# A change to a kernel

A Trainium2 kernel in Tile. Each change is traced through the code before it is run; then its result is given, and at the end why.

## The inputs

From the reference program:

~~~python
D_MODEL = 1024
BATCH = 1
SEQ = 1024
DEPTH = 1
D_MIX = D_MODEL
ATT_WIDTH = D_MIX // 2
SSD_WIDTH = D_MIX - ATT_WIDTH
HEAD_DIM = 64
N_Q_HEADS = ATT_WIDTH // HEAD_DIM
N_KV_HEADS = 2
Q_PER_KV = N_Q_HEADS // N_KV_HEADS
ROPE_AXIS_DIM = HEAD_DIM // 2
ROPE_THETA = 10000.0
Q_BLOCK = 128
GRID_W = 64
SSD_HEAD_DIM = 64
SSD_HEADS = SSD_WIDTH // SSD_HEAD_DIM
SSD_GROUPS = 2
HEADS_PER_GROUP = SSD_HEADS // SSD_GROUPS
D_STATE = 128
CONV_WIDTH = 5
CONV_CH = SSD_WIDTH + 2 * SSD_GROUPS * D_STATE
CHUNK = 128
N_DIRS = 2
D_FF = 2816
PLE_DIM = 256
N_NORMS = 4
ALPHA = (2.0 * DEPTH) ** 0.25
BETA = (8.0 * DEPTH) ** -0.25
SPLIT_SIZES = [N_Q_HEADS * HEAD_DIM, N_KV_HEADS * HEAD_DIM, N_KV_HEADS * HEAD_DIM,
               SSD_WIDTH, SSD_WIDTH, SSD_GROUPS * D_STATE, SSD_GROUPS * D_STATE,
               N_DIRS * SSD_HEADS]
IN_PROJ_WIDTH = sum(SPLIT_SIZES)
SPLIT_POINTS = [int(v) for v in np.cumsum(SPLIT_SIZES)[:-1]]
LN_EPS = 1e-5
RMS_EPS = 1e-6
~~~

The reference program's inputs, by name, type and shape:

~~~text
x: float32 [1, 1024, 1024]
p: float32 [1, 1, 1024, 256]
ln_g: float32 [1, 4, 1024]
ln_b: float32 [1, 4, 1024]
ffn1_w_in: float32 [1, 1024, 5632]
ffn1_w_out: float32 [1, 2816, 1024]
w_in: float32 [1, 1024, 2320]
q_norm: float32 [1, 64]
k_norm: float32 [1, 64]
conv_w: float32 [1, 5, 1024]
conv_b: float32 [1, 1024]
dt_bias: float32 [1, 2, 8]
a_log: float32 [1, 2, 8]
d_skip: float32 [1, 8]
ssd_norm: float32 [1, 512]
w_out: float32 [1, 1024, 1024]
ffn2_w_in: float32 [1, 1024, 5632]
ffn2_w_out: float32 [1, 2816, 1024]
ple_w: float32 [1, 256, 1024]
ple_gate_w: float32 [1, 1024, 1024]
ple_gate_b: float32 [1, 1024]
~~~

## The kernel

This version passes the check below. Parts that the changes do not touch are left out, as marked.

~~~python
import math
from contextlib import ExitStack, contextmanager
import numpy as np
import concourse.bass as bass
import concourse.tile as tile
from concourse import mybir
F32 = mybir.dt.float32
F32R = mybir.dt.float32r
BF16 = mybir.dt.bfloat16
AF = mybir.ActivationFunctionType
ALU = mybir.AluOpType
AX = mybir.AxisListType
PSUM = bass.MemoryType.PSUM
DRAM = bass.MemoryType.DRAM
P = 128
S = 1024
D = 1024
NT = S // P
KD = D // P
DFF = 2816
NF = DFF // P
GRP = 2
HD = 64
NQ = 8
NKV = 2
SSDH = 8
ALPHA = 2.0 ** 0.25
LN_EPS = 1e-5
RMS_EPS = 1e-6
NEG = -1e30
class Layer:
    def __init__(self, ctx, tc, I, out):
        self.ctx, self.tc, self.nc, self.I, self.out = ctx, tc, tc.nc, I, out
        self.const = ctx.enter_context(tc.tile_pool(name="const", bufs=1))
        self.big = ctx.enter_context(tc.tile_pool(name="big", bufs=2, space=PSUM))
        self.sm = ctx.enter_context(tc.tile_pool(name="sm", bufs=4, space=PSUM))
        self.dram = ctx.enter_context(tc.tile_pool(name="dram", bufs=1, space=DRAM))
        self.small = ctx.enter_context(tc.tile_pool(name="small", bufs=4))
        self.xp = ctx.enter_context(tc.tile_pool(name="xp", bufs=1))
        nc = self.nc
        self.ident = self.const.tile([P, P], F32, name="ident")
        nc.sync.dma_start(out=self.ident, in_=I["ident"])
        self.mhalf = self.const.tile([P, 16], F32, name="mhalf")
        nc.gpsimd.memset(self.mhalf, -0.5)
        self.pend = []
    def psb(self):
        return self.big.tile([P, 1024], F32, name="big")
    def pss(self):
        return self.sm.tile([P, 512], F32, name="sm")
    @contextmanager
    def in_order(self, *engines):
        cur = self.nc.cur_bb
        traced = cur.bb.instructions
        last = traced[-1]
        yield
        assert self.nc.cur_bb is cur
        start = next(k for k in reversed(range(len(traced))) if traced[k] is last) + 1
        dep = mybir.DependencyInfo(mybir.DependencyClass.NoSync, mybir.DependencyReason.DATA)
        before = {}
        for i in traced[start:]:
            if i.engine in engines:
                if i.engine in before:
                    self.tc.add_manual_dep(i, before[i.engine].name, dep, reason="in_order")
                before[i.engine] = i
    def lo(self, out, full, hi):
        self.nc.vector.tensor_tensor(out=out, in0=full, in1=hi.bitcast(F32), op=ALU.subtract)
    def open_ring(self, ctx, n):
        self.ring = ctx.enter_context(self.tc.tile_pool(name="ring", bufs=n, side="right"))
    def open_raw(self, ctx, n):
        self.rp = ctx.enter_context(self.tc.tile_pool(name="rawp", bufs=n, side="right"))
    def raw(self, src, n=1024):
        r = self.rp.tile([P, 1024], F32, name="raw")
        self.nc.sync.dma_start(out=r[:, :n], in_=src)
        return r
    def split(self, src, n=512, pool=None):
        b = (pool or self.ring).tile([P, 2, 512], F32R, name="blk")
        self.nc.scalar.copy(out=b[:, 0, :n], in_=src)
        self.lo(b[:, 1, :n], src, b[:, 0, :n])
        return b
    def wload(self, src, pool=None):
        r = self.raw(src)
        return [self.split(r[:, i * 512:(i + 1) * 512], pool=pool) for i in range(2)]
    def mm3(self, ps, pairs):
        n = 3 * len(pairs)
        i = 0
        for (ah, al), (bh, bl) in pairs:
            for a, b in ((ah, bl), (al, bh), (ah, bh)):
                self.nc.tensor.matmul(ps, lhsT=a, rhs=b, start=(i == 0), stop=(i == n - 1))
                i += 1
    def newton(self, r, v, n):
        V = self.nc.vector
        t = self.small.tile([P, 16], F32, name="rs_t")[:, :n]
        V.tensor_tensor(out=t, in0=r, in1=r, op=ALU.mult)
        V.tensor_tensor(out=t, in0=t, in1=v, op=ALU.mult)
        V.tensor_scalar(out=t, in0=t, scalar1=-0.5, scalar2=1.5, op0=ALU.mult, op1=ALU.add)
        V.tensor_tensor(out=r, in0=r, in1=t, op=ALU.mult)
    def rsqrt(self, out, v, n):
        self.nc.gpsimd.tensor_tensor(out=out, in0=v, in1=self.mhalf[:, :n], op=ALU.pow)
        self.newton(out, v, n)
    def new_xT(self):
        return [[self.xp.tile([P, KD, 512], F32R, name=f"x{'hl'[j]}{h}") for j in range(2)] for h in range(2)]
    def load_ln(self, ctx, i, pool=None):
        nc = self.nc
        pool = pool or ctx.enter_context(self.tc.tile_pool(name=f"lnp{i}", bufs=1))
        g = pool.tile([P, D], F32, name="ln_g")
        b = pool.tile([P, D], F32, name="ln_b")
        nc.sync.dma_start(out=g, in_=self.I["ln_g"][i:i + 1, :].broadcast_to([P, D]))
        nc.sync.dma_start(out=b, in_=self.I["ln_b"][i:i + 1, :].broadcast_to([P, D]))
        return g, b
    def ln_stats(self, a):
        nc = self.nc
        st = self.small.tile([P, 2, 6], F32, name="ln_st")
        for i in range(2):
            nc.vector.bn_stats(st[:, i], a[:, i * 512:(i + 1) * 512])
        mv = self.small.tile([P, 2], F32, name="ln_mv")
        nc.vector.bn_aggr(mv, st)
        v = self.small.tile([P, 1], F32, name="ln_v")
        nc.vector.tensor_scalar(out=v, in0=mv[:, 1:2], scalar1=LN_EPS / ALPHA ** 2, scalar2=None, op0=ALU.add)
        r = self.small.tile([P, 1], F32, name="ln_r")
        nc.gpsimd.tensor_tensor(out=r, in0=v, in1=self.mhalf[:, :1], op=ALU.pow)
        return a, mv, v, r
    def ln_apply(self, a, mv, v, r, gb):
        nc = self.nc
        self.newton(r, v, 1)
        nb = self.small.tile([P, 1], F32, name="ln_nb")
        nc.vector.scalar_tensor_tensor(out=nb, in0=mv[:, 0:1], scalar=-1.0, in1=r, op0=ALU.mult, op1=ALU.mult)
        nc.scalar.activation(out=a, in_=a, func=AF.Identity, bias=nb, scale=r)
        nc.vector.tensor_tensor(out=a, in0=a, in1=gb[0], op=ALU.mult)
        nc.gpsimd.tensor_tensor(out=a, in0=a, in1=gb[1], op=ALU.add)
    def ln_last(self, a, mv, v, r, gb, out):
        nc = self.nc
        self.newton(r, v, 1)
        nb = self.small.tile([P, 1], F32, name="ln_nb")
# ... lines 134 to 143 left out
    def to_xT(self, a, xT, t):
        nc = self.nc
        ps = self.psb().rearrange("p (k t) -> p k t", t=P)
        for k in range(KD):
            nc.tensor.transpose(out=ps[:, k], in_=a[:, k * P:(k + 1) * P], identity=self.ident)
        h, c = t // 4, (t % 4) * P
        hi = xT[h][0][:, :, c:c + P]
        nc.scalar.copy(out=hi, in_=ps)
        self.lo(xT[h][1][:, :, c:c + P], ps, hi)
    def pop(self, n=1):
        for _ in range(n):
            if self.pend:
                self.pend.pop(0)()
    def new_xS(self, ctx):
        pool = ctx.enter_context(self.tc.tile_pool(name="xE", bufs=1))
        x = self.new_xT()
        e = [[pool.tile([P, 4, 512], F32R, name=f"xE{i}{'hl'[j]}") for j in range(2)] for i in range(3)]
        lo, hi = slice(0, 4), slice(4, 8)
        X = {"B11": [v[:, lo] for v in x[0]], "B21": [v[:, hi] for v in x[0]],
             "T1": [v[:, lo] for v in x[1]], "B22": [v[:, hi] for v in x[1]]}
        for i in range(3):
            X[f"T{i + 2}"] = [v[:, :] for v in e[i]]
        return x, X
    def put(self, X, name, k, c, src):
        hi, lo = X[name]
        self.nc.scalar.copy(out=hi[:, k, c], in_=src)
        self.lo(lo[:, k, c], src, hi[:, k, c])
    def xS_sums(self, X, k, c, b12, b22, b11, b21, tmp):
        V, G = self.nc.vector, self.nc.gpsimd
        t1, t2, t3 = (tmp.tile(list(b12.shape), F32, name=f"xt{i}") for i in range(3))
        V.tensor_tensor(out=t3, in0=b22, in1=b12, op=ALU.subtract)
# ... lines 175 to 179 left out
        V.tensor_tensor(out=t2, in0=b22, in1=t1, op=ALU.subtract)
# ... lines 181 to 186 left out
    def to_xS(self, a, x, X, t, tmp):
# ... lines 188 to 191 left out
        for k in range(KD):
            nc.tensor.transpose(out=ps[:, k], in_=a[:, k * P:(k + 1) * P], identity=self.ident)
        c = slice((t % 4) * P, (t % 4 + 1) * P)
        k = slice(0, 4)
        b12 = tmp.tile([P, 4, P], F32, name="xb12")
# ... lines 197 to 199 left out
    def product(self, w, x):
        ps = self.pss()
        wv = w.rearrange("p l (k c) -> p l k c", c=P)
        self.mm3(ps, [((wv[:, 0, k], wv[:, 1, k]), (x[0][:, k], x[1][:, k])) for k in range(4)])
        return ps
    def ffn_h(self, X, wi, tmp, hD):
        nc = self.nc
        V, G, A = nc.vector, nc.gpsimd, nc.scalar
        def half(name):
            return tmp.tile([P, 512], F32, name=name)
        def first(f):
            g, u = self.raw(wi[f, 0]), self.raw(wi[f, 1])
            a11, a12, a21, a22 = g[:, :512], g[:, 512:], u[:, :512], u[:, 512:]
            p1 = half("p1")
            A.copy(out=p1, in_=self.product(self.split(a11), X["B11"]))
            sg = tmp.tile([P, S], F32, name="sg")
            V.tensor_tensor(out=sg[:, :512], in0=p1, in1=self.product(self.split(a12), X["B21"]), op=ALU.add)
            return a11, a12, a21, a22, p1, sg
# ... lines 218 to 243 left out
    def ffn_out(self, t, hs, ws, acc):
        ps = self.psb()
        c = slice((t % 4) * P, (t % 4 + 1) * P)
        for n in range(2):
            self.mm3(ps[:, n * 512:(n + 1) * 512], [((h[t // 4][:, 0, c], h[t // 4][:, 1, c]), (w[n][:, 0], w[n][:, 1])) for h, w in zip(hs, ws)])
        self.nc.vector.scalar_tensor_tensor(out=acc[t], in0=ps, scalar=0.5 / ALPHA, in1=acc[t], op0=ALU.mult, op1=ALU.add)
    def ffn_y(self, hD, wo, acc, lnp, other, after=None, mid=None):
# ... lines 251 to 279 left out
                        def apply(t=t, stats=stats):
                            self.ln_apply(*stats, lnp)
                            if after:
                                after(t)
# ... lines 284 to 287 left out
    def ple(self, tmp):
        nc, I = self.nc, self.I
        self.eD = self.dram.tile([NT, P, D], F32, name="eD")
        pT = [self.wload(I["pT"][:, k]) for k in range(2)]
        we = [self.wload(I["we"][n]) for n in range(2)]
        for t in range(NT):
# ... lines 294 to 297 left out
            e = tmp.tile([P, D], F32, name="sg")
            nc.scalar.copy(out=e, in_=ps)
            nc.sync.dma_start(out=self.eD[t], in_=e)
    def in_proj(self, c, xT):
        nc, tc, I = self.nc, self.tc, self.I
        vpool = c.enter_context(tc.tile_pool(name="qkv", bufs=1))
        V = vpool.tile([P, NT, NKV, 2, HD], F32R, name="V")
        pool = c.enter_context(tc.tile_pool(name="qk", bufs=1))
        K = pool.tile([P, NKV, 2, S], F32R, name="K")
        Q = pool.tile([P, NQ, S], F32R, name="Q")
        self.qkv = (Q, K, V)
        const = self.const
        self.dt = const.tile([P, NT, 16], F32, name="dt")
        with ExitStack() as c2:
            self.qkv_part(c2, xT)
        with ExitStack() as c2:
            self.xn_pool, wk = (c2.enter_context(tc.tile_pool(name=n, bufs=2)) for n in ("xturn", "xwork"))
            prep = self.ssd_prep(c2.enter_context(tc.tile_pool(name="prep", bufs=1)))
            self.xbc_part(c2, wk, xT, prep)
    def bcast(self, pool, name, key, n):
        t = pool.tile([P, n], F32, name=name)
        self.nc.sync.dma_start(out=t, in_=self.I[key].broadcast_to([P, n]))
        return t
    def kv_weights(self, part):
        if part == 0:
            self.wkv = []
        for k in ((0,), (3, 6))[part]:
            n = min(3, KD - k)
            r = self.raw(self.I["wkv"][:, k * 272:(k + n) * 272], n * 272)
            self.wkv += [self.split(r[:, i * 272:(i + 1) * 272], 272) for i in range(n)]
    def kv(self, t, xT):
        h, cc = t // 4, slice((t % 4) * P, (t % 4 + 1) * P)
        ps = self.pss()
        prs = []
        for k in range(KD):
            w = self.wkv[k][:, :, :272]
            prs.append(((xT[h][0][:, k, cc], xT[h][1][:, k, cc]), (w[:, 0], w[:, 1])))
        self.mm3(ps[:, :272], prs)
        return ps
    def q_weights(self):
        self.wq = [b for i in range(4) for b in self.wload(self.I["wq"][i])]
    def qq(self, t, xT):
        h, cc = t // 4, slice((t % 4) * P, (t % 4 + 1) * P)
        ps = self.pss()
        prs = []
        for k in range(KD):
            w = self.wq[k]
            prs.append(((xT[h][0][:, k, cc], xT[h][1][:, k, cc]), (w[:, 0], w[:, 1])))
        self.mm3(ps, prs)
        return ps
    def qkv_part(self, c, xT):
        nc, tc, I = self.nc, self.tc, self.I
        Q, K, V = self.qkv
        tabs = c.enter_context(tc.tile_pool(name="tabs", bufs=1))
        wk = c.enter_context(tc.tile_pool(name="qwork", bufs=2))
        cs = tabs.tile([P, NT, HD], F32, name="cs")
        sn = tabs.tile([P, NT, HD], F32, name="sn")
        nc.sync.dma_start(out=cs, in_=I["cs"])
        nc.sync.dma_start(out=sn, in_=I["sn"])
        dtb = self.bcast(tabs, "dtb", "dt_bias", 16)
        T = {}
        def tables(nm, scale):
            w = self.bcast(tabs, f"w_{nm}", f"{nm}n", HD)
            ws = self.bcast(tabs, f"ws_{nm}", f"{nm}ns", HD)
            T1 = tabs.tile([P, NT, HD], F32, name="T1")
            T2 = tabs.tile([P, NT, HD], F32, name="T2")
            for t_, a, b in ((T1, cs, w), (T2, sn, ws)):
                nc.vector.scalar_tensor_tensor(out=t_, in0=a, scalar=scale, in1=b.unsqueeze(1).broadcast_to([P, NT, HD]), op0=ALU.mult, op1=ALU.mult)
            T[nm] = (T1, T2)
        def norm(ps, nh):
            v = ps.rearrange("p (h d) -> p h d", d=HD)
            sq = wk.tile([P, nh, HD], F32, name="sq")
            nc.scalar.activation(out=sq, in_=v, func=AF.Square)
            ss = self.small.tile([P, 16], F32, name="ss")[:, :nh]
            nc.vector.reduce_sum(ss, sq, axis=AX.X)
            nc.vector.tensor_scalar(out=ss, in0=ss, scalar1=1.0 / HD, scalar2=RMS_EPS, op0=ALU.mult, op1=ALU.add)
            r = self.small.tile([P, 16], F32, name="qr")[:, :nh]
            nc.gpsimd.tensor_tensor(out=r, in0=ss, in1=self.mhalf[:, :nh], op=ALU.pow)
            return v, nh, sq, ss, r
        def rope(v, nh, m, ss, r, nm, t):
            self.newton(r, ss, nh)
            qn = wk.tile([P, nh, HD], F32, name="qn")
            nc.vector.tensor_tensor(out=qn, in0=v, in1=r.unsqueeze(2).broadcast_to([P, nh, HD]), op=ALU.mult)
            T1, T2 = (x[:, t] for x in T[nm])
            H2 = HD // 2
            for a in range(2):
                o = slice(a * H2, (a + 1) * H2)
                i = slice((1 - a) * H2, (2 - a) * H2)
                nc.vector.tensor_tensor(out=m[:, :, o], in0=qn[:, :, i], in1=T2[:, o].unsqueeze(1).broadcast_to([P, nh, H2]), op=ALU.mult)
            nc.vector.tensor_tensor(out=qn, in0=qn, in1=T1.unsqueeze(1).broadcast_to([P, nh, HD]), op=ALU.mult)
            nc.vector.tensor_tensor(out=qn, in0=qn, in1=m, op=ALU.add)
            return qn
        NK = NKV * HD
        late = []
        def kv_front(t, ps):
            nc.vector.tensor_tensor(out=self.dt[:, t], in0=ps[:, 256:272], in1=dtb, op=ALU.add)
            vv = ps[:, NK:2 * NK].rearrange("p (g d) -> p g d", d=HD)
            st = norm(ps[:, :NK], NKV)
            nc.scalar.copy(out=V[:, t, :, 0], in_=vv)
            self.lo(V[:, t, :, 1], vv, V[:, t, :, 0])
            return st
        def kv_back(t, st):
            kn = rope(*st, "k", t).unsqueeze(2).broadcast_to([P, NKV, 2, HD])
            kd = wk.tile([P, NKV, 2, 2, HD], F32R, name="qs", bufs=3)
            nc.scalar.copy(out=kd[:, :, 0], in_=kn)
            def turn():
                pt = self.pss().rearrange("p (g j t) -> p g j t", g=NKV, j=2)
                for g in range(NKV):
                    for j in range(2):
                        nc.tensor.transpose(out=pt[:, g, j], in_=kd[:, g, j].rearrange("p a d -> p (a d)").bitcast(F32), identity=self.ident)
                nc.scalar.copy(out=K[:, :, :, t * P:(t + 1) * P], in_=pt)
            late.append(turn)
            return kd[:, :, 1], kn, kd[:, :, 0]
        def q_front(t, ps):
            return norm(ps, NQ)
        def q_back(t, st):
            qs = wk.tile([P, NQ, 2, HD], F32R, name="qs", bufs=3)
            qn = rope(*st, "q", t)
            nc.scalar.copy(out=qs[:, :, 0], in_=qn)
            def turn():
                pt = self.psb().rearrange("p (h t) -> p h t", t=P)
                qv = qs.bitcast(F32)
                for hh in range(NQ):
                    nc.tensor.transpose(out=pt[:, hh], in_=qv[:, hh].rearrange("p a d -> p (a d)"), identity=self.ident)
                nc.scalar.copy(out=Q[:, :, t * P:(t + 1) * P], in_=pt)
            late.append(turn)
            return qs[:, :, 1], qn, qs[:, :, 0]
        backs, los = [], []
        def step(t, ps, front, back):
            if len(late) > 1 or not front:
                late.pop(0)()
            st = front(t, ps) if front else None
            if los:
                self.lo(*los.pop())
            if backs:
                los.append(backs.pop()())
            if front:
                backs.append(lambda: back(t, st))
        tables("q", HD ** -0.5)
        for t in range(NT):
            ps = self.qq(t, xT)
# ... lines 439 to 447 left out
        self.x0 = self.xbc_gemm(0, xT, 1)
        assert not late and not backs and not los
    def xbc_weights(self, j):
        return [b.rearrange("p l (k c) -> p l k c", c=P) for b in self.wload(self.I["wx"][j])]
    def xbc_half(self, w, xT, h, ps):
        self.mm3(ps, [((w[k // 4][:, 0, k % 4], w[k // 4][:, 1, k % 4]), (xT[h][0][:, k], xT[h][1][:, k])) for k in range(KD)])
    def xbc_gemm(self, j, xT, n):
        w = self.xbc_weights(j)
        ps = self.psb()
        for h in range(2):
            self.xbc_half(w, xT, h, ps[:, h * 512:(h + 1) * 512])
            if h or n == 1:
                self.pop(2)
        return ps
    def xbc_part(self, c, wk, xT, prep):
        nc, tc, I = self.nc, self.tc, self.I
        tabs = c.enter_context(tc.tile_pool(name="xtab", bufs=1))
        cw = tabs.tile([P, 8, 6], F32, name="cw")
        nc.sync.dma_start(out=cw, in_=I["cw"])
        self.xbn = self.dram.tile([NT, P, 768], F32, name="xbn")
        self.bcT = self.dram.tile([P, 4, S], F32, name="bcT")
        def conv(j, a, ps, c, n, o0, o1, first):
            if first:
                m = slice(max(c, o0), min(c + n, o1))
                nc.scalar.activation(out=a[:, m], in_=ps[:, m.start - c:m.stop - c], func=AF.Identity, bias=cw[:, j, 5:6], scale=cw[:, j, 2:3])
            for tap in (0, 1, 3, 4):
                d = tap - 2
                o = slice(max(o0, c - d), min(o1, c + n - d))
                if o.start < o.stop:
                    nc.vector.scalar_tensor_tensor(out=a[:, o], in0=ps[:, o.start + d - c:o.stop + d - c], scalar=cw[:, j, tap:tap + 1], in1=a[:, o], op0=ALU.mult, op1=ALU.add)
        for j in range(8):
            a = wk.tile([P, S], F32, name="conv")
# ... lines 480 to 499 left out
            if j < 6:
                xn = self.xn_pool.tile([P, NT, P], F32, name="xn_t")
                def turn(half, a=a, xn=xn, j=j):
                    pt = self.pss().rearrange("p (c t) -> p c t", t=P)
                    for q in range(4):
                        cc = half * 4 + q
                        nc.tensor.transpose(out=pt[:, q], in_=a[:, cc * P:(cc + 1) * P], identity=self.ident)
                    nc.scalar.copy(out=xn[:, half * 4:half * 4 + 4], in_=pt)
                    if half:
                        nc.sync.dma_start(out=self.xbn[:, :, j * P:(j + 1) * P].rearrange("c t d -> t c d"), in_=xn)
                self.pend += [lambda t=turn: t(0), lambda t=turn: t(1)]
    def z_weights(self, pool):
        self.wz = [b for i in range(4) for b in self.wload(self.I["wz"][i], pool)]
    def z_part(self, c, xT, between):
        nc, tc = self.nc, self.tc
        wk = c.enter_context(tc.tile_pool(name="zwork", bufs=2))
        self.zd = self.dram.tile([NT, P, 512], F32, name="zd")
        for t in range(NT):
# ... lines 518 to 527 left out
            z = wk.tile([P, 512], F32, name="z")
            nc.scalar.activation(out=z, in_=ps, func=AF.Silu)
            nc.sync.dma_start(out=self.zd[t], in_=z)
    def ssd_prep(self, wk):
        nc, tc, I = self.nc, self.tc, self.I
        V = nc.vector
        N16 = NT * 16
        def tmp(nm, dt=F32):
            return wk.tile([P, N16], dt, name=nm)
        x = self.dt.rearrange("p c j -> p (c j)")
        m, u, den, z, z2, p = (tmp(n) for n in ("pm", "pu", "pden", "pz", "pz2", "pp"))
        V.tensor_scalar(out=m, in0=x, scalar1=-1.0, scalar2=None, op0=ALU.mult)
        V.tensor_tensor(out=u, in0=m, in1=x, op=ALU.max)
        nc.scalar.activation(out=u, in_=u, func=AF.Exp, scale=-1.0)
        V.tensor_scalar(out=den, in0=u, scalar1=2.0, scalar2=None, op0=ALU.add)
        V.reciprocal(den, den)
        V.tensor_tensor(out=z, in0=u, in1=den, op=ALU.mult)
        V.tensor_tensor(out=z2, in0=z, in1=z, op=ALU.mult)
        V.tensor_scalar(out=p, in0=z2, scalar1=1.0 / 19, scalar2=None, op0=ALU.mult)
        for d in (17, 15, 13, 11, 9, 7, 5, 3):
            V.scalar_tensor_tensor(out=p, in0=p, scalar=1.0 / d, in1=z2, op0=ALU.add, op1=ALU.mult)
        V.scalar_tensor_tensor(out=p, in0=p, scalar=1.0, in1=z, op0=ALU.add, op1=ALU.mult)
        V.tensor_scalar(out=m, in0=x, scalar1=0.0, scalar2=None, op0=ALU.max)
        V.scalar_tensor_tensor(out=x, in0=p, scalar=2.0, in1=m, op0=ALU.mult, op1=ALU.add)
        A = self.bcast(wk, "pa", "a_log", 16)
        nc.scalar.activation(out=A, in_=A, func=AF.Exp)
        ldt = wk.tile([P, 2, NT, 8], F32, name="ldt")
        for d in range(2):
            V.tensor_scalar(out=ldt[:, d], in0=self.dt[:, :, d * 8:d * 8 + 8], scalar1=1e-37, scalar2=None, op0=ALU.max)
        nc.scalar.activation(out=ldt, in_=ldt, func=AF.Ln)
        adt = wk.tile([P, 2, NT, 8], F32, name="adt")
        for d in range(2):
            V.scalar_tensor_tensor(out=adt[:, d], in0=self.dt[:, :, d * 8:d * 8 + 8], scalar=-1.0, in1=A[:, d * 8:d * 8 + 8].unsqueeze(1).broadcast_to([P, NT, 8]), op0=ALU.mult, op1=ALU.mult)
        tri = wk.tile([P, 3, P], F32, name="tri")
        nc.sync.dma_start(out=tri, in_=I["tri"])
        yield
        ps = self.pss()
        for d in range(2):
            nc.tensor.matmul(ps[:, d * 64:(d + 1) * 64], lhsT=tri[:, d], rhs=adt[:, d].rearrange("p c h -> p (c h)"), start=True, stop=True)
        nc.tensor.matmul(ps[:, 128:256], lhsT=tri[:, 2], rhs=adt.rearrange("p d c h -> p (d c h)"), start=True, stop=True)
        self.Fn = wk.tile([P, NT, 16], F32, name="Fn")
        for d in range(2):
            nc.scalar.copy(out=self.Fn[:, :, d * 8:d * 8 + 8], in_=ps[:, d * 64:(d + 1) * 64].rearrange("p (c j) -> p c j", j=8))
        const = self.const
        self.eF = const.tile([P, NT, 16], F32, name="eF")
        nc.scalar.activation(out=self.eF, in_=self.Fn, func=AF.Exp)
        self.cd = const.tile([P, NT, 16], F32, name="cd")
        self.sdt = const.tile([P, NT, 16], F32, name="sdt")
        for d in range(2):
            j = slice(d * 8, d * 8 + 8)
            tot = ps[:, 128 + d * 64:192 + d * 64].rearrange("p (c j) -> p c j", j=8)
            nc.scalar.activation(out=self.cd[:, :, j], in_=tot, func=AF.Exp)
            V.tensor_tensor(out=self.sdt[:, :, j], in0=tot, in1=self.Fn[:, :, j], op=ALU.subtract)
        nc.scalar.activation(out=self.sdt, in_=self.sdt, func=AF.Exp)
        V.tensor_tensor(out=self.sdt, in0=self.sdt, in1=self.dt, op=ALU.mult)
        self.sc = [self.dram.tile([2, 3, NT, 8, P], BF16, name=f"sc{i}") for i in range(2)]
        pr = self.pss()
        pl = self.pss()
        for d in range(2):
            nc.tensor.matmul(pr[0:64, d * P:(d + 1) * P], lhsT=adt[:, d].rearrange("p c h -> p (c h)"), rhs=tri[:, d], start=True, stop=True)
            nc.tensor.transpose(out=pl[0:64, d * P:(d + 1) * P], in_=ldt[:, d].rearrange("p c h -> p (c h)"), identity=self.ident)
        FT = [wk.tile([64, 2, P], F32, name=f"FT{i}") for i in range(2)]
        nc.scalar.copy(out=FT[0], in_=pr[0:64, 0:256].rearrange("p (d l) -> p d l", d=2))
        V.tensor_tensor(out=FT[1], in0=FT[0], in1=pl[0:64, 0:256].rearrange("p (d l) -> p d l", d=2), op=ALU.subtract)
        for w in range(2):
            parts = wk.tile([64, 3, 2, P], BF16, name="Fparts")
            for i in range(3):
                V.tensor_copy(parts[:, i], FT[w])
                if i < 2:
                    V.tensor_tensor(out=FT[w], in0=FT[w], in1=parts[:, i], op=ALU.subtract)
            for d in range(2):
                nc.sync.dma_start(out=self.sc[w][d].rearrange("i c h l -> (c h) i l"), in_=parts[:, :, d])
    def attention(self, c, mixT):
        nc, tc = self.nc, self.tc
        Q, K, V = self.qkv
        pp = c.enter_context(tc.tile_pool(name="prob", bufs=2))
        ev = c.enter_context(tc.tile_pool(name="attev", bufs=1))
        pt_pool = c.enter_context(tc.tile_pool(name="ptp", bufs=2))
        units = [(qh, hp, hh) for qh in range(2) for hp in range(NQ // 2) for hh in range(2)]
        st = {}
        def scores(i):
            qh, hp, hh = units[i // 4]
            qt, h = i % 4, hp * 2 + hh
            if qt == 0:
                if hh == 0:
                    st[qh, hp] = dict(
                        raw=ev.tile([P, 512], F32, name="a_raw", bufs=2),
                        rsum=self.small.tile([P, 2, 4], F32, name="rsum"))
                st[qh, hp, hh] = [pt_pool.tile([P, KD, 512], F32R, name=n) for n in ("pth", "ptl")]
            q0 = qh * 512 + qt * P
            ps = self.psb()
            for n in range(2):
                for j in range(2):
                    nc.tensor.matmul(ps[:, n * 512:(n + 1) * 512], lhsT=Q[:, h, q0:q0 + P], rhs=K[:, h // 4, j, n * 512:(n + 1) * 512], start=j == 0, stop=j == 1)
            return ps
        def softmax(i, ps):
            qh, hp, hh = units[i // 4]
            qt = i % 4
            nm = self.small.tile([P, 1], F32, name="nm")
            nc.vector.tensor_reduce(out=nm, in_=ps, axis=AX.X, op=ALU.max, negate=True)
            pr = pp.tile([P, S], F32, name="pr")
            nc.scalar.activation(out=pr, in_=ps, func=AF.Exp, bias=nm, scale=1.0, accum_out=st[qh, hp]["rsum"][:, hh, qt:qt + 1])
            st[i] = pr
        def turn(i):
            qh, hp, hh = units[i // 4]
            qt = i % 4
            pth, ptl = st[qh, hp, hh]
            pr = st.pop(i)
            los = []
            for half in range(2):
                pt = self.pss().rearrange("p (k t) -> p k t", t=P)
                for k in range(4):
                    kk = half * 4 + k
                    nc.tensor.transpose(out=pt[:, k], in_=pr[:, kk * P:(kk + 1) * P], identity=self.ident)
                hi = pth[:, half * 4:half * 4 + 4, qt * P:(qt + 1) * P]
                nc.scalar.copy(out=hi, in_=pt)
                los.append((ptl[:, half * 4:half * 4 + 4, qt * P:(qt + 1) * P], pt, hi))
            return los
        def values(u, part):
            qh, hp, hh = units[u]
            g = (hp * 2 + hh) // 4
            pth, ptl = st[qh, hp, hh]
            if part == 0:
                st["po"] = self.pss()
            po = st["po"]
            for k in (2 * part, 2 * part + 1):
                vw = V[:, k, g].rearrange("p a d -> p (a d)")
                nc.tensor.matmul(po, lhsT=vw, rhs=pth[:, k], start=k == 0, stop=False)
                nc.tensor.matmul(po, lhsT=vw, rhs=ptl[:, k], start=False, stop=k == KD - 1)
            if part < 3:
                return
            del st[qh, hp, hh]
            raw, rsum = st[qh, hp]["raw"], st[qh, hp]["rsum"]
            tmp = ev.tile([64, 512], F32, name="a_tmp")
            nc.scalar.copy(out=tmp, in_=po[64:128])
            nc.vector.tensor_tensor(out=raw[hh * 64:(hh + 1) * 64], in0=po[0:64], in1=tmp, op=ALU.add)
            if hh:
                rinv = self.small.tile([P, 2, 4], F32, name="rinv")
                nc.vector.reciprocal(rinv, rsum)
                rx = ev.tile([P, 4, 2, 64], F32, name="rx")
                nc.gpsimd.tensor_copy(rx, rinv.rearrange("p h q -> p q h").unsqueeze(3).broadcast_to([P, 4, 2, 64]))
                st["norm"] = (qh, hp, rx, raw)
        def normalise():
            if "norm" not in st:
                return
            qh, hp, rx, raw = st.pop("norm")
            R = self.pss()
            for qt in range(4):
                nc.tensor.matmul(R[:, qt * P:(qt + 1) * P], lhsT=rx[:, qt].rearrange("p h d -> p (h d)"), rhs=self.ident, start=True, stop=True)
            nc.vector.tensor_tensor(out=raw, in0=raw, in1=R, op=ALU.mult)
            hi = mixT[qh][0][:, hp]
            nc.gpsimd.tensor_copy(hi, raw)
            nc.gpsimd.tensor_tensor(out=mixT[qh][1][:, hp], in0=raw, in1=hi.bitcast(F32), op=ALU.subtract)
        n = 4 * len(units)
        for i in range(n + 8):
            ps = scores(i) if i < n else None
            los = turn(i - 2) if 2 <= i < n + 2 else []
            if 6 <= i < n + 6:
                values((i - 6) // 4, (i - 6) % 4)
            if (i - 6) % 4 == 1:
                normalise()
            if ps is not None:
                softmax(i, ps)
            for a in los:
                self.lo(*a)
    def ssd(self, c, mixT, prepare, filler):
        nc, tc, I = self.nc, self.tc, self.I
        V, G = nc.vector, nc.gpsimd
        late = c.enter_context(tc.tile_pool(name="slate", bufs=2))
        one = c.enter_context(tc.tile_pool(name="sone", bufs=1))
        ld = c.enter_context(tc.tile_pool(name="sload", bufs=4))
        ep = c.enter_context(tc.tile_pool(name="sexp", bufs=2))
        two = c.enter_context(tc.tile_pool(name="stwo", bufs=2))
        LT = one.tile([59, NT, P], BF16, name="LT")
        RT = [one.tile([59, 8, P], BF16, name=f"RT{b}") for b in range(2)]
        mask = one.tile([P, 2, P], BF16, name="mask")
        idb = one.tile([P, P], BF16, name="idb")
        mraw = ep.tile([P, 2, P], F32, name="mraw", tag="Eb", bufs=3)
        nc.sync.dma_start(out=mraw, in_=I["mask"])
        V.tensor_copy(mask, mraw)
        V.tensor_copy(idb, self.ident)
        rraw = ep.tile([59, 8, P], F32, name="rraw", tag="Ef")
        nc.sync.dma_start(out=rraw, in_=I["rows"])
        for b in range(2):
            V.tensor_copy(RT[b], rraw)
        V.memset(LT, 1.0)
        for d in range(2):
            for i in range(3):
                nc.sync.dma_start(out=LT[32 * d + 3 + 8 * i:32 * d + 11 + 8 * i], in_=self.sc[1][d, i].rearrange("c h l -> h c l"))
        dsk = self.bcast(one, "dsk", "d_skip", 8)
        def heads(ap):
            return ap.rearrange("p (h d) -> p h d", d=HD)
        def hb(small):
            return small.unsqueeze(2).broadcast_to([P, 8, HD])
        def load_chunk(ch):
            xb = ld.tile([P, 768], F32, name="xb")
            nc.sync.dma_start(out=xb, in_=self.xbn[ch])
            bc = ld.tile([P, 4, P], F32, name="bc")
            nc.sync.dma_start(out=bc, in_=self.bcT[:, :, ch * P:(ch + 1) * P])
            loaded[ch] = xb, bc
        def rows(ch):
            for d in range(2):
                nc.sync.dma_start(out=RT[ch % 2][32 * d:32 * d + 3], in_=self.sc[0][d, :, ch])
        loaded = {}
        rows(NT - 1)
        for ch in (NT - 1, NT - 2):
            load_chunk(ch)
        rows(NT - 2)
        snorm = late.tile([P, 512], F32, name="snorm", bufs=1)
        nc.sync.dma_start(out=snorm, in_=I["ssd_norm"].broadcast_to([P, 512]))
        def offdiag(state, d, ch, bc, y):
            po = self.pss()
            for g in range(2):
                nc.tensor.matmul(po[:, g * 256:(g + 1) * 256], lhsT=bc[:, 2 + g], rhs=state[:, g * 256:(g + 1) * 256], start=True, stop=True)
            t_ = two.tile([P, 512], F32, name="toff")
            V.tensor_tensor(out=heads(t_), in0=heads(po), in1=hb(self.eF[:, ch, d * 8:d * 8 + 8]), op=ALU.mult)
            (G if d else V).tensor_tensor(out=y, in0=y, in1=t_, op=ALU.add)
        def next_state(state, d, ch, xb):
            xs = two.tile([P, 512], F32, name="xs")
            G.tensor_tensor(out=heads(xs), in0=heads(xb[:, :512]), in1=hb(self.sdt[:, ch, d * 8:d * 8 + 8]), op=ALU.mult)
            pS = self.pss()
            for g in range(2):
                nc.tensor.matmul(pS[:, g * 256:(g + 1) * 256], lhsT=xb[:, 512 + g * P:512 + (g + 1) * P], rhs=xs[:, g * 256:(g + 1) * 256], start=True, stop=True)
            new = two.tile([P, 512], F32, name="state")
            if state is None:
                V.tensor_copy(new, pS)
            else:
                G.tensor_tensor(out=heads(new), in0=heads(state), in1=hb(self.cd[:, ch, d * 8:d * 8 + 8]), op=ALU.mult)
                V.tensor_tensor(out=new, in0=new, in1=pS, op=ALU.add)
            return new
        yd = self.dram.tile([NT, P, 512], F32, name="yd")
        def front(ch):
            if ch > 1:
                load_chunk(ch - 2)
            xb, bc = loaded.pop(ch)
            rt = RT[ch % 2]
            if ch < NT - 2:
                rows(ch)
            E = []
            for d in range(2):
                pD = self.psb()
                for n in range(2):
                    o = pD[:, n * 512:(n + 1) * 512]
                    nc.tensor.matmul(o, lhsT=idb, rhs=mask[:, d].unsqueeze(1).broadcast_to([P, 4, P]), start=True, stop=False)
                    nc.tensor.matmul(o, lhsT=LT[32 * d:32 * d + 27, ch], rhs=rt[32 * d:32 * d + 27, n * 4:n * 4 + 4], start=False, stop=True)
                e = ep.tile([P, 8, P], F32, name=("Ef", "Eb")[d], bufs=2 + d)
                nc.scalar.activation(out=e.rearrange("p a b -> p (a b)"), in_=pD, func=AF.Exp)
                E.append(e)
            pcb = self.pss()
            for g in range(2):
                nc.tensor.matmul(pcb[:, g * P:(g + 1) * P], lhsT=bc[:, g], rhs=bc[:, 2 + g], start=True, stop=True)
            cb = two.tile([P, 2, P], F32, name="cb")
            nc.scalar.copy(out=cb, in_=pcb[:, :256].rearrange("p (g l) -> p g l", g=2))
            return xb, bc, E, cb
        def mid(ch, xb, bc, E, cb):
            x = heads(xb[:, :512])
            y = two.tile([P, 512], F32, name="y", bufs=3)
            G.tensor_tensor(out=heads(y), in0=x, in1=hb(dsk), op=ALU.mult)
            V.tensor_tensor(out=E[1], in0=E[1], in1=E[0], op=ALU.add)
            W = E[1]
            for g in range(2):
                V.tensor_tensor(out=W[:, 4 * g:4 * g + 4], in0=W[:, 4 * g:4 * g + 4], in1=cb[:, g].unsqueeze(1).broadcast_to([P, 4, P]), op=ALU.mult)
            return W, y
        def back(ch, xb, bc, W, y):
            py = self.pss()
            for h in range(8):
                nc.tensor.matmul(py[:, h * HD:(h + 1) * HD], lhsT=W[:, h], rhs=xb[:, h * HD:(h + 1) * HD], start=True, stop=True)
            V.tensor_tensor(out=y, in0=y, in1=py, op=ALU.add)
            nc.sync.dma_start(out=yd[ch], in_=y)
        st = None
        F, B = {}, {}
        for i in range(NT + 2):
            ch = NT - 1 - i
            if ch >= 0:
                F[ch] = front(ch)
            if i == 1:
                prepare()
            if 0 <= ch + 1 < NT:
                c1 = ch + 1
                xb, bc, E, cb = F.pop(c1)
                B[c1] = (c1, xb, bc) + mid(c1, xb, bc, E, cb)
                if st is not None:
                    offdiag(st, 1, c1, bc, B[c1][4])
                if c1 > 0:
                    st = next_state(st, 1, c1, xb)
            if ch + 2 < NT:
                back(*B.pop(ch + 2))
            if i in (4, 6, 8):
                filler()
        st = None
        prev = None
        def load_left(ch):
            load_chunk(ch)
            zs = late.tile([P, 512], F32, name="zs")
            nc.sync.dma_start(out=zs, in_=self.zd[ch])
            y = two.tile([P, 512], F32, name="y2")
            nc.sync.dma_start(out=y, in_=yd[ch])
            loaded[ch] += zs, y
        load_left(0)
        for ch in range(NT):
            if ch < NT - 1:
                load_left(ch + 1)
            xb, bc, zs, y = loaded.pop(ch)
            if st is not None:
                offdiag(st, 0, ch, bc, y)
            if ch < NT - 1:
                st = next_state(st, 0, ch, xb)
            G.tensor_tensor(out=y, in0=y, in1=zs, op=ALU.mult)
            ss = self.small.tile([P, 2], F32, name="yss")
            for g in range(2):
                sq = late.tile([P, 256], F32, name="ysq")
                nc.scalar.activation(out=sq, in_=y[:, g * 256:(g + 1) * 256], func=AF.Square, accum_out=ss[:, g:g + 1])
            V.tensor_scalar(out=ss, in0=ss, scalar1=1.0 / 256, scalar2=RMS_EPS, op0=ALU.mult, op1=ALU.add)
            r = self.small.tile([P, 2], F32, name="yr")
            self.rsqrt(r, ss, 2)
            for g in range(2):
                o = slice(g * 256, (g + 1) * 256)
                V.scalar_tensor_tensor(out=y[:, o], in0=y[:, o], scalar=r[:, g:g + 1], in1=snorm[:, o], op0=ALU.mult, op1=ALU.mult)
            if ch < 5:
                filler()
            def turn(ch=ch, y=y):
                pt = self.pss().rearrange("p (k t) -> p k t", t=P)
                for k in range(4):
                    nc.tensor.transpose(out=pt[:, k], in_=y[:, k * P:(k + 1) * P], identity=self.ident)
                cc = slice((ch % 4) * P, (ch % 4 + 1) * P)
                hi = mixT[ch // 4][0][:, 4:8, cc]
                nc.scalar.copy(out=hi, in_=pt)
                self.lo(mixT[ch // 4][1][:, 4:8, cc], pt, hi)
            if prev:
                prev()
            prev = turn
        prev()
    def out_proj(self, t, half, wm, mixT, a):
        nc = self.nc
        h, cc = t // 4, slice((t % 4) * P, (t % 4 + 1) * P)
        for n in range(2):
            m = slice(n * 512, (n + 1) * 512)
            ps = self.pss()
            self.mm3(ps, [((mixT[h][0][:, half * 4 + k, cc], mixT[h][1][:, half * 4 + k, cc]), (wm[k][n][:, 0], wm[k][n][:, 1])) for k in range(4)])
            nc.vector.scalar_tensor_tensor(out=a[:, m], in0=ps, scalar=1.0 / ALPHA, in1=a[:, m], op0=ALU.mult, op1=ALU.add)
    def gate(self, c, xT, acc, lnp):
        nc, tc, I = self.nc, self.tc, self.I
        wk = c.enter_context(tc.tile_pool(name="gwork", bufs=2))
        one = c.enter_context(tc.tile_pool(name="gone", bufs=1))
        gb = self.bcast(one, "gb", "ple_gate_b", D)
        more = c.enter_context(tc.tile_pool(name="ring4", bufs=6))
        wg = []
        for i in range(8):
            wg += self.wload(I["wg"][i // 4, i % 4], self.ring if i < 5 else more)
        waiting = []
        for t in range(NT):
            h, cc = t // 4, slice((t % 4) * P, (t % 4 + 1) * P)
            e = wk.tile([P, D], F32, name="ge")
            nc.sync.dma_start(out=e, in_=self.eD[t])
            for n in range(2):
                m = slice(n * 512, (n + 1) * 512)
                ps = self.pss()
                self.mm3(ps, [((xT[h][0][:, k, cc], xT[h][1][:, k, cc]), (wg[n * 8 + k][:, 0], wg[n * 8 + k][:, 1])) for k in range(KD)])
                if n:
                    self.pop()
                s = wk.tile([P, 512], F32, name="gs")
                nc.vector.tensor_tensor(out=s, in0=ps, in1=gb[:, m], op=ALU.add)
                nc.scalar.activation(out=s, in_=s, func=AF.Sigmoid)
                nc.vector.tensor_tensor(out=s, in0=s, in1=e[:, m], op=ALU.mult)
                nc.vector.scalar_tensor_tensor(out=acc[t][:, m], in0=s, scalar=1.0 / ALPHA, in1=acc[t][:, m], op0=ALU.mult, op1=ALU.add)
            stats = self.ln_stats(acc[t])
            if waiting:
                waiting.pop()()
            def apply(t=t, stats=stats):
                o = self.out[t * P:(t + 1) * P, :]
                if t == NT - 1:
                    return self.ln_last(*stats, lnp, o)
                self.ln_apply(*stats, lnp)
                nc.sync.dma_start(out=o, in_=acc[t])
            waiting.append(apply)
        waiting.pop()()
    def dump(self, name, ap):
        if name in self.I.get("_dbg", {}):
            self.nc.sync.dma_start(out=self.I["_dbg"][name], in_=ap)
    def ffn_work(self, c, i):
        one = c.enter_context(self.tc.tile_pool(name=f"fw{i}", bufs=1))
        class Work:
            def tile(self, shape, dt, name):
                return one.tile(shape, dt, name=name, bufs=2 if name in ("p1", "sg") else 1)
        return Work()
    def run(self):
        nc, tc, I = self.nc, self.tc, self.I
# ... lines 915 to 919 left out
        y0 = self.dram.tile([NT, P, D], F32, name="y0")
        hD = self.dram.tile([NF, P, S], F32, name="hD0")
        with ExitStack() as c:
            _, X = self.new_xS(c)
# ... lines 924 to 933 left out
        with ExitStack() as c:
            ap = c.enter_context(tc.tile_pool(name="acc0", bufs=1))
            acc = [ap.tile([P, D], F32, name=f"acc0_{t}") for t in range(NT)]
            lnp = self.load_ln(c, 0)
            other = c.enter_context(tc.tile_pool(name="ring2", bufs=8))
            for t in range(NT):
                nc.sync.dma_start(out=acc[t], in_=I["x"][t * P:(t + 1) * P, :])
            def after(t):
                nc.sync.dma_start(out=y0[t], in_=acc[t])
                if stop == 1:
                    nc.sync.dma_start(out=self.out[t * P:(t + 1) * P, :], in_=acc[t])
# ... lines 945 to 951 left out
        self.open_raw(rctx, 2)
        with ExitStack() as c:
            self.in_proj(c, xT)
            rctx.close()
            wctx.close()
            mixT = self.new_xT()
            with ExitStack() as c2:
                self.attention(c2, mixT)
        self.open_ring(wctx, 10)
        self.open_raw(rctx, 2)
        y1 = self.dram.tile([NT, P, D], F32, name="y1")
        wm = []
        done = []
        with ExitStack() as c:
            rp = c.enter_context(tc.tile_pool(name="accr", bufs=2))
            def prepare():
                wm.extend(self.wload(I["wm"][k]) for k in range(4))
            def filler():
                t = len(done)
                done.append(t)
                a = rp.tile([P, D], F32, name="accr")
                nc.sync.dma_start(out=a, in_=y0[t])
                self.out_proj(t, 0, wm, mixT, a)
                nc.sync.dma_start(out=y1[t], in_=a)
            self.ssd(c, mixT, prepare, filler)
        y2 = self.dram.tile([NT, P, D], F32, name="y2")
        hD = self.dram.tile([NF, P, S], F32, name="hD1")
        xctx = ExitStack()
        X = None
        wm = [self.wload(I["wm"][4 + k]) for k in range(4)]
        with ExitStack() as xc:
            pool = xc.enter_context(tc.tile_pool(name="xE", bufs=1))
            x = [None, None]
            lo, hi = slice(0, 4), slice(4, 8)
            X = {f"T{i + 2}": [pool.tile([P, 4, 512], F32R, name=f"xE{i}{'hl'[j]}") for j in range(2)] for i in range(3)}
            with ExitStack() as c:
                tmp = c.enter_context(tc.tile_pool(name="xtmp", bufs=2))
                rp = c.enter_context(tc.tile_pool(name="acc1", bufs=4))
                lnp = self.load_ln(c, 1)
                waiting = []
                for t in range(NT):
                    a = rp.tile([P, D], F32, name="acc1")
# ... lines 994 to 998 left out
                    def apply(t=t, a=a, stats=stats):
                        self.ln_apply(*stats, lnp)
                        nc.sync.dma_start(out=y2[t], in_=a)
                        if stop == 3:
                            nc.sync.dma_start(out=self.out[t * P:(t + 1) * P, :], in_=a)
# ... lines 1004 to 1006 left out
                    if t == 3:
                        x[0] = [self.xp.tile([P, KD, 512], F32R, name=f"x{'hl'[j]}0") for j in range(2)]
# ... lines 1009 to 1011 left out
                    if t == 7:
                        x[1] = [self.xp.tile([P, KD, 512], F32R, name=f"x{'hl'[j]}1") for j in range(2)]
# ... lines 1014 to 1025 left out
        with ExitStack() as c:
            ap = c.enter_context(tc.tile_pool(name="acc2", bufs=1))
            acc = [ap.tile([P, D], F32, name=f"acc2_{t}") for t in range(NT)]
            with ExitStack() as c2:
                lnp = self.load_ln(c2, 2)
                other = c2.enter_context(tc.tile_pool(name="ring3", bufs=8))
# ... lines 1032 to 1038 left out
def layer_kernel(tc, I, out):
    with ExitStack() as ctx:
        layer = Layer(ctx, tc, I, out)
        with layer.in_order(mybir.EngineType.PE):
            layer.run()
def host_arrays(inputs):
    f = {k: np.asarray(v, np.float32) if np.asarray(v).dtype == np.float32 else np.asarray(v) for k, v in inputs.items()}
    c = np.ascontiguousarray
    A = {}
# ... lines 1048 to 1057 left out
    w = f["w_in"][0]
    perm = np.concatenate([np.arange(0, HD, 2), np.arange(1, HD, 2)])
    q = w[:, :512].reshape(D, NQ, HD)[:, :, perm].reshape(D, 512)
    k = w[:, 512:640].reshape(D, NKV, HD)[:, :, perm].reshape(D, 128)
    v = w[:, 640:768]
    z = w[:, 768:1280]
# ... lines 1064 to 1066 left out
    def two(m):
        return c(m.reshape(4, 2, P, 512).transpose(0, 2, 1, 3).reshape(4, P, 1024))
# ... lines 1069 to 1084 left out
    A["a_log"] = c(f["a_log"][0].reshape(1, 16))
    A["d_skip"] = c(f["d_skip"][0].reshape(1, 8))
    A["ssd_norm"] = c(f["ssd_norm"])
    A["ple_gate_b"] = c(f["ple_gate_b"])
    A["ident"] = np.eye(P, dtype=np.float32)
    i = np.arange(P)
    le = (i[:, None] <= i[None, :]).astype(np.float32)
    A["tri"] = c(np.stack([le, le.T, np.ones((P, P), np.float32)], 1))
    A["mask"] = c(np.stack([(1 - le) * np.float32(NEG), (1 - le.T) * np.float32(NEG)], 1))
    rows = np.zeros((59, 8, P), np.float32)
    for part in range(3):
        for h in range(8):
            rows[3 + part * 8 + h, h] = -1.0
            rows[35 + part * 8 + h, h] = -1.0
    A["rows"] = rows
    t = np.arange(S)
    inv = np.float32(10000.0) ** (-np.arange(0, 32, 2, dtype=np.float32) / np.float32(32))
    ang = np.concatenate([(t // 64).astype(np.float32)[:, None] * inv, (t % 64).astype(np.float32)[:, None] * inv], -1).astype(np.float32)
    co, si = np.cos(ang).astype(np.float32), np.sin(ang).astype(np.float32)
    A["cs"] = c(np.concatenate([co, co], -1).reshape(NT, P, HD).transpose(1, 0, 2))
    A["sn"] = c(np.concatenate([-si, si], -1).reshape(NT, P, HD).transpose(1, 0, 2))
    return A
def kernel(**inputs):
# ... lines 1108 to 1110 left out
    arrays, I = {}, {}
    for name, a in host_arrays(inputs).items():
        arrays[f"in_{name}_dram"] = a
        I[name] = nc.dram_tensor(f"in_{name}_dram", a.shape, mybir.dt.from_np(a.dtype), kind="ExternalInput").ap()
    out = nc.dram_tensor("out_0_dram", (S, D), F32, kind="ExternalOutput").ap()
    with tile.TileContext(nc, schedule_with_timeline_sim=True) as tc:
        layer_kernel(tc, I, out)
    r = _run(nc, [arrays], core_ids=[0])
    return r.results[0]["out_0_dram"].reshape(1, S, D)
~~~

## The check

Each version is built for the chip and then run in the instruction-level simulator with its race detector on. The run must end, and the outputs must be finite and agree with the reference within bounds. A version can fail by a data race, a semaphore race, a deadlock, NaN or inf, wrong values, a read of memory that it has not written, or a refusal by the build. The simulator fills memory that was never written with NaN and refuses most reads of bytes that still belong to an earlier tile. Tile gives a tile its slot at its first write; tiles of one tag take their slots in the order in which the code first writes them, while other ready work may be reordered; a deadlock over slots is found when the kernel is built.

## Change 1, to the kernel above

~~~diff
--- before.py
+++ after.py
@@ -702,23 +702,6 @@
         RT = [one.tile([59, 8, P], BF16, name=f"RT{b}") for b in range(2)]
         mask = one.tile([P, 2, P], BF16, name="mask")
         idb = one.tile([P, P], BF16, name="idb")
-        mraw = ep.tile([P, 2, P], F32, name="mraw", tag="Eb", bufs=3)
-        nc.sync.dma_start(out=mraw, in_=I["mask"])
-        V.tensor_copy(mask, mraw)
-        V.tensor_copy(idb, self.ident)
-        rraw = ep.tile([59, 8, P], F32, name="rraw", tag="Ef")
-        nc.sync.dma_start(out=rraw, in_=I["rows"])
-        for b in range(2):
-            V.tensor_copy(RT[b], rraw)
-        V.memset(LT, 1.0)
-        for d in range(2):
-            for i in range(3):
-                nc.sync.dma_start(out=LT[32 * d + 3 + 8 * i:32 * d + 11 + 8 * i], in_=self.sc[1][d, i].rearrange("c h l -> h c l"))
-        dsk = self.bcast(one, "dsk", "d_skip", 8)
-        def heads(ap):
-            return ap.rearrange("p (h d) -> p h d", d=HD)
-        def hb(small):
-            return small.unsqueeze(2).broadcast_to([P, 8, HD])
         def load_chunk(ch):
             xb = ld.tile([P, 768], F32, name="xb")
             nc.sync.dma_start(out=xb, in_=self.xbn[ch])
@@ -729,12 +712,29 @@
             for d in range(2):
                 nc.sync.dma_start(out=RT[ch % 2][32 * d:32 * d + 3], in_=self.sc[0][d, :, ch])
         loaded = {}
-        rows(NT - 1)
-        for ch in (NT - 1, NT - 2):
-            load_chunk(ch)
-        rows(NT - 2)
-        snorm = late.tile([P, 512], F32, name="snorm", bufs=1)
-        nc.sync.dma_start(out=snorm, in_=I["ssd_norm"].broadcast_to([P, 512]))
+        with self.in_order(mybir.EngineType.SP):
+            rraw = ep.tile([59, 8, P], F32, name="rraw", tag="Ef")
+            nc.sync.dma_start(out=rraw, in_=I["rows"])
+            mraw = ep.tile([P, 2, P], F32, name="mraw", tag="Eb", bufs=3)
+            nc.sync.dma_start(out=mraw, in_=I["mask"])
+            V.memset(LT, 1.0)
+            for d in range(2):
+                for i in range(3):
+                    nc.sync.dma_start(out=LT[32 * d + 3 + 8 * i:32 * d + 11 + 8 * i], in_=self.sc[1][d, i].rearrange("c h l -> h c l"))
+            load_chunk(NT - 1)
+            for b in range(2):
+                V.tensor_copy(RT[1 - b], rraw)
+                rows(NT - 1 - b)
+            load_chunk(NT - 2)
+            V.tensor_copy(mask, mraw)
+            V.tensor_copy(idb, self.ident)
+            dsk = self.bcast(one, "dsk", "d_skip", 8)
+            snorm = late.tile([P, 512], F32, name="snorm", bufs=1)
+            nc.sync.dma_start(out=snorm, in_=I["ssd_norm"].broadcast_to([P, 512]))
+        def heads(ap):
+            return ap.rearrange("p (h d) -> p h d", d=HD)
+        def hb(small):
+            return small.unsqueeze(2).broadcast_to([P, 8, HD])
         def offdiag(state, d, ch, bc, y):
             po = self.pss()
             for g in range(2):
~~~

### Trace

1. Inventory of the diff, in its order.
   - Hunk 1 removes the setup from between `idb` and `load_chunk`: `mraw` (tag Eb), `mask`, `idb`, `rraw` (tag Ef), the two `RT` copies, the `LT` memset and six `LT` DMAs, `dsk`, and the helpers `heads` and `hb`.
   - Hunk 2 removes `rows(NT - 1)`, the two chunk loads, `rows(NT - 2)` and `snorm`. It writes everything again inside `with self.in_order(mybir.EngineType.SP):`, with `rraw` ahead of `mraw`, `LT` before `RT`, and `mask`, `idb`, `dsk` and `snorm` last. `heads` and `hb` follow the block.
   - Tags, buffer counts, shapes, dtypes and pools keep their values. No PSUM tile and no hand-written semaphore is involved.

2. Names come first. The block calls `load_chunk` and `rows`, whose definitions stay above it. `load_chunk` ends with `loaded[ch] = xb, bc`, and `loaded = {}` is the line just before the block. `heads` and `hb` are used in `offdiag`, `next_state` and `mid`, all defined and called after the block. `dsk` and `snorm` are bound inside a `with`, which opens no Python scope, so `mid` and the second sweep still see them. No name is read before it is bound.

3. The loop over `b`, run by hand with NT = 8.
   - b=0: `V.tensor_copy(RT[1 - b], rraw)` fills RT[1]. `rows(NT - 1 - b)` is rows(7), which writes `RT[ch % 2]` = RT[1], partitions 0:3 and 32:35.
   - b=1: RT[0] is filled, then rows(6) writes RT[0].
   
   Each copy precedes the rows DMA into the same buffer, so the full 59-partition copy does not wipe the three-row parts. With the index written as `RT[b]` the copy at b=1 would have overwritten rows(7); `1 - b` avoids this. The write-after-write pair (Vector, then DMA) is on one tile, and Tile derives the wait from access history.

4. Do the consumers still meet the right contents? front(7) uses rt = RT[1], front(6) uses RT[0], and neither calls rows, because `if ch < NT - 2` is false. front(5) calls rows(5) into RT[1], after the matmuls of front(7) that read it; that write-after-read pair is the old one. front(0) calls rows(0) into RT[0] after front(2). All 59 partitions of both RT tiles are written by the copy, so slices 0:27 and 32:59 read only written bytes.

5. LT: `V.memset(LT, 1.0)` comes before the six DMAs. These write 3:11, 11:19, 19:27 for d=0 and 35:43, 43:51, 51:59 for d=1. They are disjoint, and rows 0:3 and 32:35 stay at 1.0. The source `self.sc[1]` is written at the end of `ssd_prep`, whose remaining call site is in left-out lines; the trace position of that call relative to ssd is unchanged.

6. What does `in_order` add? It takes `last = traced[-1]` at entry, and on exit walks the instructions after it. For each SP instruction it calls `add_manual_dep(i, before[i.engine].name, dep, ...)`: the later one depends on the earlier one. The chain is rraw, mraw, six LT DMAs, xb7, bc7, RT1 twice, RT0 twice, xb6, bc6, dsk, snorm: eighteen DMAs, seventeen edges. `assert self.nc.cur_bb is cur` holds, since no `If` or loop construct is opened inside. The outer call for PE is at its own yield, holds its own `last` and `before`, and adds edges only among PE instructions. Nesting adds nothing to the instruction list.

7. Could the edges be mistaken for completion order, leaving a race? The class is NoSync, so they fix issue order only; the Trainium skill's page on DMA states that two DMAs through one engine are not ordered by completion. So every pair of neighbours in the chain is tested for shared bytes. rraw and mraw are different tiles. The LT slices are disjoint by step 5. xb and bc are different tiles. The two rows DMAs take partitions 0:3 and 32:35. dsk and snorm are separate. No neighbour reads what the previous one wrote, so even a NoSync edge replacing a tracked edge between them would expose no shared bytes. Real dependencies run through Vector copies or older DRAM writers, which are not edge targets here.

8. Deadlock over the new chain. Each SP DMA may wait on:
   - rraw and mraw: memory freed by the earlier pools; both come before every block consumer.
   - LT DMAs: the memset, which waits on LT's memory, and sc[1].
   - xb7 and bc7: the xbn and bcT writers, traced earlier.
   - RT1 rows: the RT[1] copy, which waits on rraw, the chain's first link.
   - RT0 rows: the RT[0] copy, the same.
   - xb6, bc6, dsk, snorm: earlier DRAM or input, and fresh slots.
   
   The Vector copy of `mraw` now sits after the RT copies, and no chain member waits for it. A cycle would need some edge pointing forward in trace order. The chain edges, data edges and PE edges all point backwards. Nothing before the block waits for anything inside it.

9. Slots. Tag Ef has two slots: rraw takes the first, e(7, d=0) the second, and e(6, d=0) reuses rraw's after both RT copies. Tag Eb has three: mraw, e(7), e(6), then e(5) takes mraw's after the mask copy. The mask copy is traced before front(7), whose mask matmul needs it anyway, so the release never depends on something later. xb and bc have four slots; chunks 7 and 6 take two in the old order, front(7) loads 5 and front(6) loads 4. At front(5) the fifth load reuses chunk 7's slot, which is last read by `back(7)` at i=2, later in trace than front(5)'s load of chunk 3. Does that block? In iteration 2 the scores matmuls of front(5) use bc of chunk 5 and RT[1], not chunk 3, so PE can go on to back(7) and release the slot. These later loads lie outside the SP chain, which closed at snorm.

10. Operand legality. DMAs move F32 to F32 or BF16 to BF16 on SP, so no cast occurs; the F32 to BF16 conversions remain Vector copies. The broadcasts for dsk and snorm are sources. All operands are in SBUF or DRAM. Space is unchanged, since the same tiles sit in the same pools with the same counts.

11. Weighing. The riskiest new accesses are the rows DMAs into RT alongside the interleaved copies, closed by `V.tensor_copy(RT[1 - b], rraw)` matching `rows(NT - 1 - b)` through `RT[ch % 2]`. The next risk is the SP chain, closed by every edge going backwards in trace. Left-out lines cover only code that the diff does not touch. The forecast is that the version passes, with a small reserve for how the builder treats manual edges on DMA instructions.

Verdict before the run: it passes the check (chance of passing: 93 in 100).

### Result

The version passed the check.

## Why change 1 passed

A near version produced NaN or inf:

~~~text
NonfiniteError: dt.float32@big_9323_set:[[1024, 128], [1, 1024]]_acted has 1081 nonfinite elements, 0.824737548828125%
~~~

From that version to this one:

~~~diff
--- before.py
+++ after.py
@@ -724,5 +724,5 @@
             load_chunk(NT - 1)
             for b in range(2):
-                V.tensor_copy(RT[b], rraw)
+                V.tensor_copy(RT[1 - b], rraw)
                 rows(NT - 1 - b)
             load_chunk(NT - 2)
~~~

The easiest place to break is the interleaving of the `RT` fills with `rows`. `rows(7)` writes partitions 0:3 and 32:35 of `RT[ch % 2]`, that is `RT[1]`, so the full copy into `RT[1]` must be traced first. `V.tensor_copy(RT[1 - b], rraw)` fills `RT[1]` before `rows(7)` and `RT[0]` before `rows(6)`.

With `RT[b]`, the pass b=0 fills `RT[0]` and then writes `rows(7)` into `RT[1]`. The pass b=1 copies `rraw` over all 59 partitions of `RT[1]`. `host_arrays` sets `rraw` only in rows from 3 and from 35 upward, so the rows meant for the cumulative sum become zero. Tile keeps these writes in code order, so no race is reported.

For chunk 7 the exponent in `pD` then loses its positional term and keeps the subtracted one. That is a positive value where the decays are large, and `AF.Exp` likely overflows. The message fits: a `big` set that was `_acted`, 1024 wide, with 1081 nonfinite elements, about 0.82% of 131072. It does not name the chunk. The rule, that the later write wins, comes from the code.

On a chip. No chip run of this version is shown, and a pass in the simulator leaves that open.

The trace in hindsight. Step 3 decided it: it ran both trips and named the overwrite of `rows(7)` that the near version then showed, though it did not follow it to an overflowing `Exp`. Recounted: eighteen SP DMAs, seventeen edges, two Ef and three Eb slots, four `xb` slots with the fifth load at `front(5)`. The pass settles in the checker the doubts about the nested `in_order`, the SP chain and slot deadlock. Step 5 leaned on left-out lines for when `ssd_prep` resumes, and step 7 partly on a guess about what a NoSync edge could replace.

To carry over. When setup copies are interleaved with partial DMAs into alternating buffers, compute both indices for each trip and check that each full copy precedes the partial write into the same buffer. Tile preserves the written order of such overlapping writes into one tile, so a wrong order of them gives bad values and not a race.
